# A change to a kernel

A Trainium2 kernel in Tile. Each change is traced through the code before it is run; then its result is given, and at the end why.

## The inputs

From the reference program:

~~~python
D_MODEL = 1024
BATCH = 1
SEQ = 512
DEPTH = 1
DEC_BATCH = 1
DEC_SEQ = 32
PAST_LEN = 512
CHUNK = 64
D_MIX = D_MODEL
RET_WIDTH = D_MIX // 2
RET_HEADS = 4
RET_DK = RET_WIDTH // RET_HEADS
RET_DV = RET_WIDTH // RET_HEADS
RET_ROPE_BASE = 10000.0
ATT_WIDTH = D_MIX - RET_WIDTH
ATT_HEADS = 8
ATT_DH = ATT_WIDTH // ATT_HEADS
ATT_ROT = ATT_DH // 4
IDX_HEADS = 8
IDX_DH = 64
IDX_ROT = IDX_DH // 4
TOPK_MAX = 256
ROPE_THETA = 500000.0
Q_BLOCK = 128
D_FF = 2816
LN_EPS = 1e-5
ALPHA = (2.0 * DEPTH) ** 0.25
BETA = (8.0 * DEPTH) ** -0.25
NEG = -1e30
IN_SIZES = (RET_WIDTH, RET_WIDTH, RET_HEADS * RET_DV, RET_HEADS * RET_DV,
            ATT_WIDTH, ATT_WIDTH, ATT_WIDTH, IDX_HEADS * IDX_DH, IDX_DH, IDX_HEADS)
IN_BETA = (1.0, 1.0, BETA, 1.0, 1.0, 1.0, BETA, 1.0, 1.0, 1.0)
D_IN = sum(IN_SIZES)
kernel_name = "hybrid_retention_dsa_streaming_encoder_step"
F32 = jnp.float32
_drawn_inputs = setup_inputs
def setup_inputs(seed: int = 0) -> dict:
    key = jax.random.key(seed)
    ks = jax.random.split(key, 32)
    nrm = jax.random.normal
    d_in_scale = jnp.asarray(np.concatenate([np.full((s,), b, np.float32) for s, b in zip(IN_SIZES, IN_BETA)]))
    return {
        'x_prompt': nrm(ks[0], (BATCH, SEQ, D_MODEL), F32),
        'x_sample': nrm(ks[1], (DEC_BATCH, DEC_SEQ, D_MODEL), F32),
        'c_prompt': nrm(ks[2], (BATCH, D_MODEL), F32),
        'c_sample': nrm(ks[3], (DEC_BATCH, D_MODEL), F32),
        'cache_k': nrm(ks[4], (DEPTH, DEC_BATCH, PAST_LEN, ATT_HEADS, ATT_DH), F32),
        'cache_v': nrm(ks[5], (DEPTH, DEC_BATCH, PAST_LEN, ATT_HEADS, ATT_DH), F32),
        'cache_idx_k': nrm(ks[6], (DEPTH, DEC_BATCH, PAST_LEN, IDX_DH), F32),
        'state_ret': nrm(ks[7], (DEPTH, DEC_BATCH, RET_HEADS, RET_DK, RET_DV), F32),
        'w_cond': nrm(ks[8], (DEPTH, D_MODEL, 9 * D_MODEL), F32) * (0.1 * D_MODEL ** -0.5),
        'b_cond': nrm(ks[9], (DEPTH, 9 * D_MODEL), F32) * 0.01,
        'ffn1_w_gate': nrm(ks[10], (DEPTH, D_MODEL, D_FF), F32) * D_MODEL ** -0.5,
        'ffn1_w_up': nrm(ks[11], (DEPTH, D_MODEL, D_FF), F32) * D_MODEL ** -0.5,
        'ffn1_w_down': nrm(ks[12], (DEPTH, D_FF, D_MODEL), F32) * (BETA * D_FF ** -0.5),
        'ln1_g': 1.0 + 0.02 * nrm(ks[13], (DEPTH, D_MODEL), F32),
        'ln1_b': 0.02 * nrm(ks[14], (DEPTH, D_MODEL), F32),
        'w_in': nrm(ks[15], (DEPTH, D_MODEL, D_IN), F32) * (D_MODEL ** -0.5) * d_in_scale,
        'w_out': nrm(ks[16], (DEPTH, D_MIX, D_MODEL), F32) * (BETA * D_MIX ** -0.5),
        'ln2_g': 1.0 + 0.02 * nrm(ks[17], (DEPTH, D_MODEL), F32),
        'ln2_b': 0.02 * nrm(ks[18], (DEPTH, D_MODEL), F32),
        'ffn2_w_gate': nrm(ks[19], (DEPTH, D_MODEL, D_FF), F32) * D_MODEL ** -0.5,
        'ffn2_w_up': nrm(ks[20], (DEPTH, D_MODEL, D_FF), F32) * D_MODEL ** -0.5,
        'ffn2_w_down': nrm(ks[21], (DEPTH, D_FF, D_MODEL), F32) * (BETA * D_FF ** -0.5),
        'ln3_g': 1.0 + 0.02 * nrm(ks[22], (DEPTH, D_MODEL), F32),
        'ln3_b': 0.02 * nrm(ks[23], (DEPTH, D_MODEL), F32),
    }
def setup_inputs(seed=0):
    import zlib
    import numpy as np
    out = dict(_drawn_inputs(seed))
    spreads = {}
    factors = {'ln2_g': 2.846, 'ln2_b': 2.875, 'ln3_g': 2.819, 'ln3_b': 2.91}
    for name, (base, spread) in spreads.items():
        noise = np.random.default_rng([zlib.crc32(name.encode()), seed]).standard_normal(out[name].shape)
        drawn = base * np.exp(spread * noise) if base else spread * noise
        out[name] = __import__('jax').numpy.asarray(drawn.astype(out[name].dtype))
    for name, factor in factors.items():
        out[name] = (out[name] * factor).astype(out[name].dtype)
    return out
~~~

## The kernel

This version passes the check below. Parts that the changes do not touch are left out, as marked.

~~~python
import math
from contextlib import ExitStack
import numpy as np
import concourse.bass as bass
import concourse.tile as tile
from concourse import mybir
from concourse._compat import with_exitstack
F32 = mybir.dt.float32
FR = mybir.dt.float32r
I32 = mybir.dt.int32
AF = mybir.ActivationFunctionType
ALU = mybir.AluOpType
NOSYNC = mybir.DependencyInfo(mybir.DependencyClass.NoSync, mybir.DependencyReason.DATA)
P = 128
D = 1024
ND = D // P
TP = 512
TS = 32
T = TP + TS
HT = T // 2
FF = 2816
NF = FF // P
ALPHA = 2.0 ** 0.25
EPS = 1e-5
NEG = -1e30
MARK = -3.4e38
GAM = [1.0 - 2.0 ** (-5.0 - h) for h in range(4)]
HALVES = ((0, HT), (HT, T))
SEGS = ((((0, HT), 0),), (((HT, TP), 0), ((TP, T), 1)))
DOWN_G = ((0, 8), (8, 15), (15, 22))
AHEAD = 3
@with_exitstack
def encoder_layer_kernel(ctx, tc, xT, cT, wc1, w_cond, b_condT, lnp, w_gu1, w_dn1, w_in, w_out, w_gu2, w_dn2,
                         ckT, cv, cikT, s0, cmat, ropes, dec, csm,
                         yT, akT, avT, ikT, st_p, st_s):
    nc = tc.nc
    ctx.enter_context(nc.allow_low_precision("operands are split exactly into two float32r parts"))
    const = ctx.enter_context(tc.tile_pool(name="const", bufs=1))
    up = ctx.enter_context(tc.tile_pool(name="up", bufs=34))
    wr = ctx.enter_context(tc.tile_pool(name="wr", bufs=3))
    wh = ctx.enter_context(tc.tile_pool(name="wh", bufs=4))
    sp = ctx.enter_context(tc.tile_pool(name="sp", bufs=4))
    sm = ctx.enter_context(tc.tile_pool(name="sm", bufs=4))
    pp = ctx.enter_context(tc.tile_pool(name="pp", bufs=4, space=bass.MemoryType.PSUM))
    def unit(name, dt=F32):
        return up.tile([P, 2, T], dt, name=name, tag="u")
    def scr(name, shape=None, dt=F32):
        return sp.tile(shape or [P, T], dt, name=name, tag="s", bufs=3)
    def half_scr(name, shape=None):
        return sp.tile(shape or [P, HT], F32, name=name, tag="t", bufs=4)
    def bank(tag, name):
        return pp.tile([P, 512], F32, name=name, tag=tag, bufs=dict(a=3, l=2, t=2, o=1)[tag])
    last = {}
    def ordered(kind, r):
        if kind in last:
            tc.add_manual_dep(r.ins, last[kind], NOSYNC, reason="order of issue")
        last[kind] = r.ins.name
    def load(*a):
        ordered("load", nc.sync.dma_start(*a))
    def mm(*a, **kw):
        ordered("pe", nc.tensor.matmul(*a, **kw))
    def turned(*a):
        ordered("pe", nc.tensor.transpose(*a))
# ... lines 64 to 66 left out
    def resume(job, base):
        n = next(job, None)
        if n is not None:
            jobs.append((base + n, job))
    def spawn(job):
        resume(job, now[0] + 1)
    def tick():
        now[0] += 1
        due = [j for t, j in jobs if t <= now[0]]
        jobs[:] = [x for x in jobs if x[0] > now[0]]
        for job in due:
            resume(job, now[0])
    c_sb = const.tile([P, ND, 2], F32, name="c_sb")
    load(c_sb, cT)
    cm = const.tile([P, 2 * P + 32], F32, name="cm")
    ident, ones, e0 = cm[:, 0:P], cm[:, P:2 * P], cm[:, 2 * P:]
    bc = const.tile([P, 72], F32, name="bc")
    modT = const.tile([P, 2, 72], F32, name="modT")
    lp = const.tile([P, 6, ND], F32, name="lp")
    cz = const.tile([P, ND, 32], F32, name="cz")
    nc.vector.memset(cz, 0.0)
    ct = const.tile([P, ND, 2], F32, name="ct")
    nc.scalar.activation(ct, c_sb, AF.Tanh, scale=0.5)
    nc.vector.tensor_scalar(ct, ct, 0.5, 0.5, op0=ALU.mult, op1=ALU.add)
    nc.vector.tensor_mul(cz[:, :, 0:2], ct, c_sb)
    def mod(r, m):
        return modT[:, r, 8 * m:8 * m + 8]
    def fetch_w(src, n, name):
        raw = wr.tile([P, ND, P], F32, name=f"wr_{name}", tag="wr")
        load(raw[:, :n, :], src)
        return raw
    def split_w(raw, n, name, lo_eng=None, pool=None, pin=False):
        if pool is None:
            hl = wh.tile([P, 2, ND, P], FR, name=f"wh_{name}", tag="wh")
            hi, lo = hl[:, 0], hl[:, 1]
        else:
            hi, lo = (pool.tile([P, ND, P], FR, name=f"wu_{name}", tag="u") for _ in range(2))
        c = nc.scalar.copy(hi[:, :n, :], raw[:, :n, :])
        if pin:
            tc.keep_in_program_order(c)
        (lo_eng or nc.gpsimd).tensor_tensor(lo[:, :n, :], raw[:, :n, :], hi[:, :n, :].bitcast(F32), op=ALU.subtract)
        return hi, lo
    def mm3(ps, hl, k, act, a, b, start, stop):
        hi, lo = hl
        mm(ps, hi[:, k, :], act[:, 0, a:b], start=start, stop=False)
        mm(ps, hi[:, k, :], act[:, 1, a:b], start=False, stop=False)
        mm(ps, lo[:, k, :], act[:, 0, a:b], start=False, stop=stop)
    stream = []
    split = []
    def ensure(n):
        while len(split) < n and stream:
            src, cnt, kw = stream.pop(0)
            split.append(split_w(fetch_w(src, cnt, "w"), cnt, "w", **kw))
    def next_w():
        ensure(1 + AHEAD)
        return split.pop(0)
    def queue_w(src, n=ND, **kw):
        stream.append((src, n, kw))
    def new_h(name):
        return [unit(f"{name}{d}", FR) for d in range(ND)]
    def k_outer(accs, act, i, step=2):
        a, b = HALVES[i]
        for k in range(ND):
            for hl, ps in accs:
                mm3(ps, hl, k, act[k], a, b, k == 0, k == ND - 1)
            if k % step == step - 1:
                tick()
    def ffn_mm(st, h, which, i):
        hls, banks = st
        if hls[which] is None:
            hls[which] = next_w()
        a, b = HALVES[i]
        ps = bank("a" if which == 0 else "lt"[i], f"gu{which}_{i}")[:, :HT]
        for k in range(ND):
            mm3(ps, hls[which], k, h[k], a, b, k == 0, k == ND - 1)
        banks[which, i] = ps
        tick()
    def ffn_act(st, hid, i):
        a, b = HALVES[i]
        pg, pu = st[1][0, i], st[1][1, i]
        t = half_scr("tnh")
        nc.scalar.activation(t, pg, AF.Tanh, scale=0.5)
        nc.vector.scalar_tensor_tensor(t, t, 1.0, pg, op0=ALU.add, op1=ALU.mult)
        nc.vector.tensor_tensor(t, t, pu, op=ALU.mult)
        nc.scalar.copy(hid[:, 0, a:b], t)
        nc.vector.tensor_tensor(hid[:, 1, a:b], t, hid[:, 0, a:b].bitcast(F32), op=ALU.subtract)
    def ffn_up(h, hid):
        st = [None, None], {}
        for which in range(2):
            for i in range(2):
                ffn_mm(st, h, which, i)
        for i in range(2):
            ffn_act(st, hid, i)
    def xv(xr, d):
        return xr[d // 2][:, d % 2, :]
    def proj_residual(act, xr, coef, order, finish, need=()):
        last = order[-1][2] - 1
        hls, banks, left = {}, {}, {}
        Q = scr("Q", [P, 2, HT])
        S = scr("S", [P, 2, HT])
        def shift(i):
            a, b = HALVES[i]
            Si, Qi = S[:, i], Q[:, i]
            nc.vector.tensor_add(Si, xv(xr, 0)[:, a:b], xv(xr, 1)[:, a:b])
            nc.vector.tensor_add(Si, Si, xv(xr, 2)[:, a:b])
            nc.vector.tensor_add(Si, Si, xv(xr, 3)[:, a:b])
            pr = sp.tile([P, HT], FR, name="shr", tag="t", bufs=4)
            nc.scalar.copy(pr, Si)
            yield 1
            pc = bank("t", "shp")
            mm(pc[:, :HT], onesr, pr, start=True, stop=True)
            c = half_scr("shc")
            nc.scalar.copy(c, pc[:, :HT])
            cb = c.unsqueeze(1).to_broadcast([P, 2, HT])
            for j in range(4):
                nc.vector.tensor_tensor(xr[j][:, :, a:b], xr[j][:, :, a:b], cb, op=ALU.subtract)
            nc.vector.scalar_tensor_tensor(Si, c, -4.0, Si, op0=ALU.mult, op1=ALU.add)
            for d in range(4):
                xe = xv(xr, d)[:, a:b]
                if d == 0:
                    nc.scalar.activation(Qi, xe, AF.Square)
                else:
                    t = half_scr("sq")
                    nc.scalar.activation(t, xe, AF.Square)
                    nc.vector.tensor_add(Qi, Qi, t)
            for d in waiting[i]:
                gather(d, i)
            waiting[i] = None
        waiting = [[], []]
        def gather(d, i):
            a, b = HALVES[i]
            x = xv(xr, d)
            t = half_scr("sq")
            nc.scalar.activation(t, x[:, a:b], AF.Square)
            nc.vector.tensor_add(S[:, i], S[:, i], x[:, a:b])
            nc.vector.tensor_add(Q[:, i], Q[:, i], t)
        for d, k0, k1, i in order:
            if (d, k0) not in hls:
                hl = next_w()
                hls.update({(d, k): (hl, k - k0) for k in range(k0, k1)})
            if (d, i) not in banks:
                banks[d, i] = bank("al"[i], f"dn{i}")
            a, b = HALVES[i]
            while i and not flags.issuperset(need):
                tick()
            ps = banks[d, i]
            for k in range(k0, k1):
                hl, e = hls[d, k]
                mm3(ps[:, :HT], hl, e, act[k], a, b, k == 0, k == last)
            if k1 - 1 < last:
                tick()
                continue
            x = xv(xr, d)
            for (sa, sb), r in SEGS[i]:
                nc.vector.scalar_tensor_tensor(x[:, sa:sb], ps[:, sa - a:sb - a], coef[r][:, d:d + 1], x[:, sa:sb],
                                               op0=ALU.mult, op1=ALU.add)
            if d == 3:
                spawn(shift(i))
            if d > 3:
                if waiting[i] is None:
                    gather(d, i)
                else:
                    waiting[i].append(d)
            if d == 7:
                spawn(finish(i, S, Q))
            tick()
    def ln_half(xr, S, Q, i):
        a, b = HALVES[i]
        pm = bank("t", "pm")
        mm(pm[:, :HT], ones, S[:, i], start=True, stop=True)
        pv = bank("t", "pv")
        mm(pv[:, :HT], ones, Q[:, i], start=True, stop=True)
        v, z = half_scr("lnv"), half_scr("lnz")
        y = sp.tile([P, HT], F32, name="lny", tag="rs", bufs=2)
        nc.scalar.activation(z, pm[:, :HT], AF.Square)
        nc.vector.scalar_tensor_tensor(v, pv[:, :HT], EPS, z, op0=ALU.add, op1=ALU.subtract)
        m = half_scr("lnm")
        nc.scalar.copy(m, pm[:, :HT])
        mean = m.unsqueeze(1).to_broadcast([P, 2, HT])
        for j in range(4):
            eng = nc.vector if j == 3 and i else nc.gpsimd
            eng.tensor_tensor(xr[j][:, :, a:b], xr[j][:, :, a:b], mean, op=ALU.subtract)
        rsqrt(v, y, z)
        return y
    def rsqrt(v, y, z):
        nc.vector.tensor_scalar(z, v.bitcast(I32), -2.0 ** -24, 0.5 * (127.0 - 0.043), op0=ALU.mult, op1=ALU.add)
        nc.scalar.activation(y, z, AF.Exp, scale=math.log(2.0))
        for f in (1.00017, 1.0):
            nc.vector.scalar_tensor_tensor(z, y, -0.5 * f, y, op0=ALU.mult, op1=ALU.mult)
            nc.vector.tensor_tensor(z, z, v, op=ALU.mult)
            nc.vector.scalar_tensor_tensor(y, z, 1.5 * f, y, op0=ALU.add, op1=ALU.mult)
    def ln_to_h(xr, G, B, name, first, gap):
        hn = []
        rs = [None, None]
        def finish(i, S, Q):
            yield 1
            rs[i] = ln_half(xr, S, Q, i)
            if i == 0:
                yield 3
                ensure(4)
                hn.extend(new_h(name))
            a0 = HALVES[i][0]
            for d in range(ND):
                if i == 0 and d == first:
                    yield gap
                x, h = xv(xr, d), hn[d]
                t = half_scr("ht")
                for (a, b), r in SEGS[i]:
                    u = t[:, a - a0:b - a0]
                    nc.vector.scalar_tensor_tensor(u, x[:, a:b], G[r][:, d:d + 1], rs[i][:, a - a0:b - a0],
                                                   op0=ALU.mult, op1=ALU.mult)
                    nc.scalar.activation(h[:, 0, a:b], u, AF.Identity, bias=B[r][:, d:d + 1])
                    nc.vector.scalar_tensor_tensor(h[:, 1, a:b], u, B[r][:, d:d + 1], h[:, 0, a:b].bitcast(F32),
                                                   op0=ALU.add, op1=ALU.subtract)
        return hn, rs, finish
    def residual_next(xr, rs, al, j):
        for i, (a, b) in enumerate(HALVES):
            rb = rs[i].unsqueeze(1).to_broadcast([P, 2, HT])
            tc.keep_in_program_order(nc.gpsimd.tensor_tensor(xr[j][:, :, a:b], xr[j][:, :, a:b], rb, op=ALU.mult))
        for d in (2 * j, 2 * j + 1):
            tc.keep_in_program_order(nc.scalar.activation(xv(xr, d), xv(xr, d), AF.Identity, bias=al[1][:, d:d + 1],
                                                          scale=al[0][:, d:d + 1]))
    def small(name):
        return const.tile([P, ND], F32, name=name)
    def mod_consts(n, msh, msc, lg, lb):
        G, B = [], []
        for r in range(2):
            g, bb = small(f"G{n}{r}"), small(f"B{n}{r}")
            nc.vector.tensor_scalar(g, mod(r, msc), 1.0, None, op0=ALU.add)
            nc.vector.tensor_mul(bb, g, lb)
            nc.vector.tensor_add(bb, bb, mod(r, msh))
            nc.vector.tensor_mul(g, g, lg)
            G.append(g)
            B.append(bb)
        return G, B
    def gate_coef(n, m, c):
        out = []
        for r in range(2):
            g = small(f"C{n}{r}")
            nc.vector.tensor_scalar(g, mod(r, m), c, c, op0=ALU.mult, op1=ALU.add)
            out.append(g)
        return out
    def alpha_ln(n, lg, lb):
        ag, ab = small(f"ag{n}"), small(f"ab{n}")
        nc.vector.tensor_scalar(ag, lg, ALPHA, None, op0=ALU.mult)
        nc.vector.tensor_scalar(ab, lb, ALPHA, None, op0=ALU.mult)
        return ag, ab
    DN = [(d, *g, i) for d in range(6) for g in DOWN_G for i in range(2)]
    DN += [(6, 0, 8, 0), (6, 0, 8, 1), (6, 8, 15, 0), (6, 8, 15, 1), (6, 15, 22, 0)]
    DN += [(7, *g, 0) for g in DOWN_G] + [(6, 15, 18, 1), (6, 18, 22, 1)] + [(7, *g, 1) for g in DOWN_G]
    OUT = [(d, 0, 8, i) for i in range(2) for d in range(ND)]
    def queue_ffn(w_gu, w_dn, f0):
        for f in range(f0, NF):
            for which in range(2):
                queue_w(w_gu[f, which])
        for d in range(ND):
            for k0, k1 in DOWN_G:
                queue_w(w_dn[d][:, k0:k1, :], k1 - k0)
    queue_ffn(w_gu1, w_dn1, 2)
    for c in range(4):
        queue_w(w_in[c], lo_eng=nc.gpsimd if c else nc.vector, pool=up)
    for c in [4] + [17 + hh + 4 * j for hh in range(4) for j in range(3)] + [
            5 + c + 4 * j for c in range(4) for j in range(3)] + [29, 30, 31, 32]:
        queue_w(w_in[c])
    for d in range(ND):
        queue_w(w_out[d], lo_eng=nc.vector if d % 2 else None, pool=up if d > 3 else None)
    for which in range(2):
        queue_w(w_gu2[0, which], pool=up)
    queue_ffn(w_gu2, w_dn2, 1)
    xr = [unit(f"xr{j}") for j in range(4)]
    h = new_h("h1_")
    g1 = const.tile([P, 2, ND], F32, name="g1")
    sts = [([None, None], {}) for _ in range(2)]
    ACC = ((0, 0, 0, "a"), (0, 0, 1, "a"), (0, 1, 0, "a"), (0, 1, 1, "o"), (1, 0, 0, "t"), (1, 0, 1, "t"), (1, 1, 0, "l"))
    done = [0] * len(ACC)
    def catch_up(n, top):
        f, which, i, tag = ACC[n]
        hls, banks = sts[f]
        a, b = HALVES[i]
        if top > done[n] and done[n] == 0:
            banks[which, i] = bank(tag, "gu_e")[:, :HT]
        while done[n] < top:
            k = done[n]
            mm3(banks[which, i], hls[which], k, h[k], a, b, k == 0, k == ND - 1)
            done[n] += 1
    wcs, raws = [], []
    for d in range(ND):
        for q in range(2):
            wcs.append(up.tile([P, 4, 256], F32, name="wc1", tag="u"))
# ... lines 356 to 364 left out
    def pinned(r):
        tc.keep_in_program_order(r)
    def c1_part(pc, d, q):
        w = wcs[2 * d + q]
        for k in range(4):
            for e in range(2):
                j = 2 * (k % 2) + e
                mm(pc[32 * j:32 * j + 32, 0:P], cz[:, 4 * q + k, :], w[:, k, P * e:P * e + P],
                   start=(q == 0 and k < 2), stop=(q == 1 and k > 1), tile_position=(0, 32 * j), skip_group_check=True)
    c1b = bank("l", "c1")
    for d in range(ND):
        pc = c1b[:, 2 * P * (d % 2):2 * P * (d % 2) + 2 * P]
        c1_part(pc, d, 0)
        c1_part(pc, d, 1)
        me = half_scr("me", [P, P])
        pinned(nc.scalar.copy(me, pc[:, 0:P]))
        if d in (0, 1, 2, 7):
            n = min(d, 3)
            sts[n // 2][0][n % 2] = split_w(raws[n], ND, "gu_e", nc.vector if n in (1, 2) else None,
                                            up if n < 2 else None, True)
        for n in range(2, len(ACC)):
            catch_up(n, d - (n // 2 if n < 6 else 8))
        turned(pc[:, P:2 * P], me, ident)
        v = pc[:, P:2 * P].rearrange("p (k e z) -> p k e z", k=2, z=32)
        m = modT[:, :, 0:16].rearrange("p r (e x) -> p e r x", e=2)[:, :, :, d]
        bb = bc[:, 0:16].rearrange("p (e x) -> p e x", e=2)[:, :, d:d + 1].to_broadcast([P, 2, 2])
        nc.vector.tensor_tensor(m, v[:, 0, :, 0:2], bb, op=ALU.add)
        nc.vector.tensor_tensor(m, v[:, 1, :, 0:2], m, op=ALU.add)
        nc.vector.tensor_scalar(g1[:, :, d:d + 1], modT[:, :, 8 + d:9 + d], 1.0, None, op0=ALU.add)
        x = xv(xr, d)
        for i in range(2):
            a0, b0 = HALVES[i]
            f = half_scr("hf")
            for (a, b), r in SEGS[i]:
                nc.vector.tensor_scalar(f[:, a - a0:b - a0], x[:, a:b], g1[:, r, d:d + 1], modT[:, r, d:d + 1],
                                        op0=ALU.mult, op1=ALU.add)
            pinned(nc.scalar.copy(h[d][:, 0, a0:b0], f))
            nc.vector.tensor_tensor(h[d][:, 1, a0:b0], f, h[d][:, 0, a0:b0].bitcast(F32), op=ALU.subtract)
        for n in range(2):
            catch_up(n, d)
    for top in (ND - 1, ND):
        for n in range(len(ACC)):
            catch_up(n, top)
    ensure(AHEAD)
    onesr = const.tile([P, P], FR, name="onesr")
    nc.vector.tensor_scalar(onesr, ones, 2.0, None, op0=ALU.mult)
# ... lines 411 to 428 left out
    def cond():
        for m in range(2, 9):
            acc = [up.tile([P, 1024], F32, name=f"ca{m}_{r}", tag="u") for r in range(2)]
            for d in range(ND):
                w = up.tile([P, 1024], F32, name=f"wc{m}_{d}", tag="u")
                load(w, w_cond[d * P:(d + 1) * P, 1024 * m:1024 * m + 1024])
                for r in range(2):
                    c = cz[:, d, r:r + 1]
                    if d == 0:
                        nc.vector.tensor_scalar(acc[r], w, c, None, op0=ALU.mult)
                    else:
                        nc.vector.scalar_tensor_tensor(acc[r], w, c, acc[r], op0=ALU.mult, op1=ALU.add)
                yield 1 if d % 4 < 3 else 2
            spawn(cond_done(m, acc))
    hid = []
    for f in range(NF):
        hid.append(unit("hid", FR))
        if f < 2:
            if f == 1:
                ffn_mm(sts[1], h, 1, 1)
            for i in range(2):
                ffn_act(sts[f], hid[f], i)
        else:
            ffn_up(h, hid[f])
        if f == 1:
            for j in range(4):
                nc.gpsimd.tensor_scalar(xr[j], xr[j], ALPHA, 0.0, op0=ALU.mult, op1=ALU.add)
            spawn(cond())
    C1 = gate_coef(1, 2, 0.25)
    al1 = alpha_ln(1, lp[:, 0, :], lp[:, 1, :])
    al2 = alpha_ln(2, lp[:, 2, :], lp[:, 3, :])
    G2, B2 = mod_consts(2, 3, 4, lp[:, 0, :], lp[:, 1, :])
    h, rs, fin = ln_to_h(xr, G2, B2, "h2_", 4, 1)
    proj_residual(hid, xr, C1, DN, fin)
    C2 = gate_coef(2, 5, 1.0)
    C3 = gate_coef(3, 8, 0.25)
    G3, B3 = mod_consts(3, 6, 7, lp[:, 2, :], lp[:, 3, :])
    xd = nc.dram_tensor("x_spill", [4, P, 2 * T], F32, kind="Internal").ap()
    def project(evac):
        hl = next_w()
        for i, (a, b) in enumerate(HALVES):
            ps = bank("a", "in")[:, :HT]
            for k in range(ND):
                mm3(ps, hl, k, h[k], a, b, k == 0, k == ND - 1)
            evac(ps, a, b)
            tick()
    SWAP = list(range(32))
    for q_ in range(8):
        SWAP[q_], SWAP[q_ + 8] = q_ + 8, q_
    def taken(name):
        zs = unit(name)
        def evac(ps, a, b):
            nc.scalar.copy(zs[:, 0, a:b], ps)
        return zs, evac
    def rope_start(zs, out):
        z, sw = zs[:, 0, :], zs[:, 1, :]
        nc.vector.stream_shuffle(sw, z, SWAP)
        nc.gpsimd.tensor_mul(sw, sw, tabA[:, 1, :])
        nc.vector.tensor_mul(out, z, tabA[:, 0, :])
    def rope_end(zs, out):
        nc.vector.tensor_add(out, out, zs[:, 1, :])
    def rope_partial(zs, out):
        rope_start(zs, out)
        rope_end(zs, out)
    def project_full(out):
        sw = scr("sw")
        def evac(ps, a, b):
            nc.scalar.copy(sw[0:64, a:b], ps[64:128])
            nc.scalar.copy(sw[64:128, a:b], ps[0:64])
            nc.vector.tensor_mul(out[:, a:b], ps, tabR[:, 0, a:b])
        project(evac)
        nc.gpsimd.tensor_mul(sw, sw, tabR[:, 1, :])
        nc.gpsimd.tensor_add(out, out, sw)
    def other(s):
        return slice(64 - 64 * s, 128 - 64 * s)
    def own(s):
        return slice(64 * s, 64 * s + 64)
    def stack(dst, src, s):
        nc.scalar.copy(dst[own(s)], src[own(s)])
        nc.vector.tensor_tensor(dst[other(s)], src[own(s)], dst[own(s)].bitcast(F32), op=ALU.subtract)
    def spread(hi, lo, src, s):
        nc.scalar.copy(hi[own(s)], src[own(s)])
        nc.scalar.copy(hi[other(s)], src[own(s)])
        nc.gpsimd.tensor_tensor(lo[own(s)], src[own(s)], hi[own(s)].bitcast(F32), op=ALU.subtract)
        nc.vector.tensor_tensor(lo[other(s)], src[own(s)], hi[own(s)].bitcast(F32), op=ALU.subtract)
    hls = [next_w() for c in range(4)]
    misc = unit("misc")
    cs = misc[:, 0, 0:276]
    load(cs, csm)
    gk = cs[:, 0:16]
    gks = cs[:, 16:20]
    gq = cs[:, 20:148]
    sel = cs[:, 148:276]
    iqz = misc[:, 0, 288:544]
    nc.gpsimd.memset(iqz, 0.0)
    cik = misc[:, 1, 0:512]
    load(cik, cikT)
# ... lines 526 to 530 left out
    for i, (a, b) in enumerate(HALVES):
        accs = [(hls[c], bank(("aaao", "lltt")[i][c], "in")[:, :HT]) for c in range(4)]
        k_outer(accs, h, i)
        for c, (_, ps) in enumerate(accs):
# ... lines 535 to 539 left out
    ISC = (8.0 ** -0.5) * (64.0 ** -0.5)
# ... lines 541 to 544 left out
    def head_weights():
        yield 0
        piw = bank("t", "piw")
        for t in range(4):
            turned(piw[:, t * P:(t + 1) * P], z[:, t * P:(t + 1) * P], ident)
        nc.vector.tensor_scalar(iw, piw.rearrange("p (t f) -> p t f", t=4)[:, :, 64:72], ISC, None, op0=ALU.mult)
        piw = bank("t", "piws")
        turned(piw[0:32, 0:P], z[:, TP:T], ident)
        for hh in range(8):
            j = hh % 4
            nc.vector.tensor_scalar(iws[32 * j:32 * j + 32, hh // 4:hh // 4 + 1], piw[0:32, 64 + hh:65 + hh], ISC,
                                    None, op0=ALU.mult)
    spawn(head_weights())
    iq = []
    def index_query(c, zs):
        q = scr("iqf")
        rope_partial(zs, q)
        st = unit("iqs", FR)
        for s in range(2):
            hh = 2 * c + s
            stack(st[:, s, 0:TP], q[:, 0:TP], s)
            nc.gpsimd.tensor_copy(iqz[own(s), 32 * hh:32 * hh + 32], q[own(s), TP:T])
        iq.append(st)
    zs4, ev4 = taken("zs")
    def queries():
        for c in range(4):
            index_query(c, (*zss[1:], zs4)[c])
            yield 1
        spawn(indexer())
# ... lines 574 to 577 left out
    def indexer():
# ... lines 579 to 582 left out
        for t in range(1, 4):
            L = P * (t + 1)
            acc = work[t]
            for hh in range(8):
                ps = bank("o" if hh % 2 else "l", "isc")
                lq = iq[hh // 2][:, hh % 2, t * P:(t + 1) * P]
                mm(ps[:, :L], lq, iks[:, 0, 0:L], start=True, stop=False)
                mm(ps[:, :L], lq, iks[:, 1, 0:L], start=False, stop=True)
                rl = scr("rl")
                nc.scalar.activation(rl[:, :L], ps[:, :L], AF.Relu)
                if hh == 0:
                    nc.vector.tensor_scalar(acc, rl[:, :L], iw[:, t, hh:hh + 1], None, op0=ALU.mult)
                else:
                    nc.vector.scalar_tensor_tensor(acc, rl[:, :L], iw[:, t, hh:hh + 1], acc, op0=ALU.mult,
                                                   op1=ALU.add)
# ... lines 598 to 618 left out
    def topk():
        for t, rate in ((1, 3), (2, 2), (3, 1), ('s', 1)):
# ... lines 621 to 623 left out
            for n in range(17 if t == 's' else 16):
                m8 = sm.tile([P, 8], F32, name="m8", tag="m8")
# ... lines 626 to 630 left out
            if t != 's':
                L = P * (t + 1)
# ... lines 633 to 636 left out
    def spill():
        yield 0
        for j in range(4):
            nc.sync.dma_start(xd[j], xr[j].rearrange("p a t -> p (a t)"))
    spawn(spill())
    def value_chunk(V, vsm, out, flag):
        z = scr("vz")
        def evac(ps, a, b):
            nc.scalar.copy(z[:, a:b], ps)
        def turn():
            yield 1
            pt = bank("t", "vt")
            for t in range(4):
                turned(pt[:, t * P:(t + 1) * P], z[:, t * P:(t + 1) * P], ident)
            nc.scalar.copy(V, pt)
            pt = bank("t", "vts")
            turned(pt[0:32, 0:P], z[:, TP:T], ident)
            nc.vector.tensor_copy(vsm, pt[0:32, 0:P])
            yield 1
            flags.add(flag)
# ... lines 657 to 659 left out
        spawn(turn())
    def wait_for(*need):
        while not flags.issuperset(need):
            yield 1
    load(tabR, ropes[1])
    ret = [unit(f"ret{j}") for j in range(2)]
    def retention(hh):
# ... lines 667 to 678 left out
        sa, sb = unit("rsA"), unit("rsB")
# ... lines 680 to 684 left out
        V = vu[:, 0, 0:512]
# ... lines 686 to 748 left out
    def head_norm(parts):
        n = len(parts)
        stt = sm.tile([P, n, 6], F32, name="bst", tag="bst")
        mv = sm.tile([P, n, 2], F32, name="bmv", tag="bmv")
        w = sm.tile([P, 3, n], F32, name="hnw", tag="hnw")
# ... lines 754 to 762 left out
    def softmax_rows(Pt, mx):
        nm = sm.tile([P, 1], F32, name="nm", tag="nm")
        nc.vector.tensor_scalar(nm, mx, -0.125, None, op0=ALU.mult)
        l = sm.tile([P, 1], F32, name="l", tag="l")
        nc.scalar.activation(Pt, Pt, AF.Exp, bias=nm, scale=0.125, accum_out=l)
        rl = sm.tile([P, 1], F32, name="rl", tag="rl")
        nc.vector.reciprocal(rl, l)
        nc.vector.tensor_scalar(Pt, Pt, rl, None, op0=ALU.mult)
    def masked(Pt, ps, bias, mx):
        nc.vector.tensor_tensor_reduce(out=Pt, in0=ps, in1=bias, scale=1.0, scalar=-3.0e38, op0=ALU.add, op1=ALU.max,
                                       accum_out=mx)
    Vs, stacks = {}, {}
    def pair_inputs(c):
# ... lines 776 to 778 left out
        V = unit("aV")
# ... lines 780 to 782 left out
        def keys(zs):
            rope_start(zs, k)
            yield 1
            rope_end(zs, k)
            nc.sync.dma_start(akT[c], k)
            yield 0
            for s in range(2):
                spread(st[1][:, s, 0:TP], st[2][:, s, 0:TP], k[:, 0:TP], s)
            nc.gpsimd.tensor_copy(kn, k[:, TP:T])
        def queries(zs):
            rope_start(zs, q)
            yield 1
            rope_end(zs, q)
            yield 0
            for s in range(2):
                stack(st[0][:, s, 0:TP], q[:, 0:TP], s)
            for s in range(2):
                nc.gpsimd.tensor_copy(qz[own(s), 32 * s:32 * s + 32], q[own(s), TP:T])
        for job in (keys, queries):
            zs, evac = taken("zs")
# ... lines 803 to 806 left out
        value_chunk(V[:, 0, 0:512], V[0:32, 1, 128:256], avT[c], ("pair", c))
    mixed = {}
    def mixed_part(m, src, a, b):
        nc.scalar.copy(mixed[m][:, 0, a:b], src)
        nc.vector.tensor_tensor(mixed[m][:, 1, a:b], src, mixed[m][:, 0, a:b].bitcast(F32), op=ALU.subtract)
    def sample_attention(g):
        yield from wait_for(("mask", 's'), ("pair", 2 * g + 1), ("att", 2 * g + 1))
        ck = unit("ck")
        load(ck[:, :, 0:512], ckT[2 * g:2 * g + 2].rearrange("c p t -> p c t"))
        cvt = up.tile([P, 4, 256], F32, name="cvt", tag="u")
        load(cvt, cv[g])
        yield 1
        ps, p2 = bank("l", "sl"), bank("l", "sl2")
# ... lines 820 to 828 left out
        mx = sm.tile([P, 2], F32, name="mx2", tag="mx2")
        masked(Pt[:, 0:512], ps, work['s'][:, 0:512], mx[:, 0:1])
        masked(Pt[:, 512:544], p2[:, 0:32], work['s'][:, 512:544], mx[:, 1:2])
        m = sm.tile([P, 1], F32, name="mxs", tag="mx")
# ... lines 833 to 839 left out
        PT = pu[:, 1, 0:512]
        nc.scalar.copy(PT, pt)
        PT2 = half_scr("PsT2", [P, P])
        nc.scalar.copy(PT2[0:32], pt2[0:32, 0:P])
        yield 1
        po = bank("l", "spo")
        for j in range(4):
            hh = 4 * g + j
            pc = po[64 * (j % 2):64 * (j % 2) + 64, 32 * (j // 2):32 * (j // 2) + 32]
            for t in range(4):
                mm(pc, cvt[:, t, 64 * j:64 * j + 64], PT[:, t * P + 32 * j:t * P + 32 * j + 32], start=(t == 0),
                   stop=False, skip_group_check=True)
            v = Vs[hh // 2][0:32, 1, 128 + 64 * (j % 2):192 + 64 * (j % 2)]
            mm(pc, v, PT2[0:32, 32 * j:32 * j + 32], start=False, stop=True, skip_group_check=True)
        for e in range(2):
            mixed_part(4 + 2 * g + e, po[:, 32 * e:32 * e + 32], TP, T)
        flags.add(("sample", g))
    def attention():
        tiles = [(c, t) for c in range(4) for t in range(4)]
        pipe = [None] * 3
        pus, outs = {}, {}
        def logits(c, t):
            L = P * (t + 1)
            qs, kh, kl = stacks[c]
            for s in range(2):
                ps = bank("l", "lg")
                lq = qs[:, s, t * P:(t + 1) * P]
                mm(ps[:, :L], lq, kh[:, s, 0:L], start=True, stop=False)
                mm(ps[:, :L], lq, kl[:, s, 0:L], start=False, stop=True)
                pu = unit("Pu")
                mx = sm.tile([P, 1], F32, name="mx", tag="mx")
# ... lines 871 to 873 left out
        def turn(c, t):
            L = P * (t + 1)
            for s in range(2):
                pu = pus[c, t, s]
                pt = bank("t", "pt")
                for kt in range(t + 1):
                    turned(pt[:, kt * P:(kt + 1) * P], pu[:, 0, kt * P:(kt + 1) * P], ident)
                nc.scalar.copy(pu[:, 1, :L], pt[:, :L])
        def values(c, t):
            if t == 0:
                outs[c] = bank("o", "po")
                mixed[4 + c] = unit("mx", FR)
            po, V = outs[c], Vs[c][:, 0, 0:512]
            for s in range(2):
# ... lines 888 to 897 left out
        while tiles or any(pipe):
            item = None
            if tiles and flags.issuperset([("pair", tiles[0][0]), ("mask", tiles[0][1])]):
                item = tiles.pop(0)
            if pipe[2]:
# ... lines 903 to 916 left out
    def reload():
        for j in range(4):
            load(xr[j].rearrange("p a t -> p (a t)"), xd[j])
        yield 3
        for j in range(4):
            residual_next(xr, rs1, al1, j)
            yield 1
    rs1 = rs
    for hh in range(4):
        mixed[hh] = unit("mx", FR)
        if hh == 0:
            xr = [unit(f"xq{j}") for j in range(4)]
# ... lines 929 to 931 left out
        def gated(ps, a, b):
            t = half_scr("rgt")
            nc.scalar.activation(t, ps, AF.Tanh, scale=0.5)
            nc.vector.scalar_tensor_tensor(t, t, 1.0, ps, op0=ALU.add, op1=ALU.mult)
            nc.vector.tensor_mul(t, t, rt[:, a:b])
            mixed_part(hh, t, a, b)
        project(gated)
    while ("att0", 3) not in flags:
        tick()
    h, rs, fin = ln_to_h(xr, G3, B3, "h3_", 3, 4)
    proj_residual(mixed, xr, C2, OUT, fin, [("sample", 1)])
    hid = [unit("hid", FR), unit("hid", FR)]
    sts = [([next_w(), next_w()], {}) for f in range(2)]
    for i in range(2):
        for f in range(2):
            for which in range(2):
                sts[f][1][which, i] = bank(("aaao", "lltt")[i][2 * f + which], "gu_e")[:, :HT]
        k_outer([(sts[f][0][w], sts[f][1][w, i]) for f in range(2) for w in range(2)], h, i)
        for f in range(2):
            ffn_act(sts[f], hid[f], i)
    def residual():
        yield 2
        for j in range(4):
            residual_next(xr, rs, al2, j)
            yield 1
    spawn(residual())
    for f in range(2, NF):
        hid.append(unit("hid", FR))
        ffn_up(h, hid[f])
    def finish_out(i, S, Q):
        a, b = HALVES[i]
        if i == 0:
            yield 1
        y = ln_half(xr, S, Q, i)
        yb = y.unsqueeze(1).to_broadcast([P, 2, HT])
        xs = [xr[j][:, :, a:b] for j in range(4)]
        for j in range(4):
            (nc.gpsimd if j == 3 else nc.vector).tensor_tensor(xs[j], xs[j], yb, op=ALU.mult)
        for d in range(ND):
            x = xs[d // 2][:, d % 2]
            g, bb = lp[:, 4, d:d + 1], lp[:, 5, d:d + 1]
            if d in ((5, 7), (3, 5, 7))[i]:
                r = nc.vector.tensor_scalar(x, x, g, bb, op0=ALU.mult, op1=ALU.add)
            else:
                r = nc.scalar.activation(x, x, AF.Identity, bias=bb, scale=g)
            tc.keep_in_program_order(r)
            if d < 2:
                nc.sync.dma_start(yT[d][:, a:b], x)
            elif d % 2:
                nc.sync.dma_start(yT[d - 1:d + 1].rearrange("d p t -> p d t")[:, :, a:b], xs[d // 2])
    proj_residual(hid, xr, C3, DN, finish_out)
    while jobs:
        tick()
_OUTS = [((ND, P, T), "float32"), ((4, P, T), "float32"), ((4, P, T), "float32"), ((64, T), "float32"),
         ((4, P, P), "float32"), ((4, P, P), "float32")]
def _rope_tables():
    f = np.float32
    pos = np.arange(T, dtype=f)
    out = np.zeros((2, P, 2, T), f)
    def cs(rot, base):
        inv = (f(1.0) / (f(base) ** (np.arange(0, rot, 2, dtype=f) / f(rot)))).astype(f)
        ang = pos[:, None] * inv[None, :]
        return np.cos(ang).T, np.sin(ang).T
    c, s = cs(16, 500000.0)
    out[0, :, 0, :] = 1.0
    for r0 in (0, 64):
        out[0, r0:r0 + 8, 0], out[0, r0 + 8:r0 + 16, 0] = c, c
        out[0, r0:r0 + 8, 1], out[0, r0 + 8:r0 + 16, 1] = -s, s
    c, s = cs(128, 10000.0)
    out[1, 0:64, 0], out[1, 64:128, 0] = c, c
    out[1, 0:64, 1], out[1, 64:128, 1] = -s, s
    return out
def _consts():
    m = np.arange(P)
# ... lines 1006 to 1014 left out
    for h in range(4):
# ... lines 1016 to 1018 left out
        csm[:, 20 + 32 * h:52 + 32 * h] = g[h] ** (np.arange(32)[None, :] + 1)
    return cmat, dec.astype(np.float32), csm.astype(np.float32)
def _in_columns():
    r = np.arange
    ik, iw = r(4096, 4160), r(4160, 4168)
    cols = [np.concatenate([ik, iw, ik[:56]])]
    for base in (3584, 2560, 2048, 3072, 0, 512, 1024, 1536):
        cols += [r(base + P * c, base + P * c + P) for c in range(4)]
    return cols
def kernel(x_prompt, x_sample, c_prompt, c_sample, cache_k, cache_v, cache_idx_k, state_ret,
           w_cond, b_cond, ffn1_w_gate, ffn1_w_up, ffn1_w_down, ln1_g, ln1_b, w_in, w_out, ln2_g, ln2_b,
           ffn2_w_gate, ffn2_w_up, ffn2_w_down, ln3_g, ln3_b):
    import concourse.bacc as _bacc
    from concourse.bass_utils import run_bass_kernel_spmd as _run
    A = np.asarray
    cmat, dec, csm = _consts()
    def blocks(w):
        w = A(w)
        k, n = w.shape[0] // P, w.shape[1] // P
        return w.reshape(k, P, n, P).transpose(2, 1, 0, 3)
    def gate_up(g, u):
        return np.stack([blocks(g[0]), blocks(u[0])], axis=1)
    win, wc = A(w_in)[0], A(w_cond)[0]
    ins = {
# ... lines 1043 to 1051 left out
        "w_out": blocks(A(w_out)[0]),
        "w_gu2": gate_up(A(ffn2_w_gate), A(ffn2_w_up)),
        "w_dn2": blocks(A(ffn2_w_down)[0]),
        "ckT": A(cache_k)[0, 0].reshape(512, 512).T.reshape(4, P, 512),
        "cv": A(cache_v)[0, 0].reshape(4, P, 2, 256).transpose(2, 1, 0, 3),
        "cikT": np.concatenate([A(cache_idx_k)[0, 0].T] * 2, 0),
        "s0": A(state_ret)[0, 0],
        "cmat": cmat, "ropes": _rope_tables(), "dec": dec, "csm": csm,
    }
    nc = _bacc.Bacc("TRN2", target_bir_lowering=False, num_devices=1)
    arrays, args = {}, []
    for name, a in ins.items():
        a = np.ascontiguousarray(a)
        arrays[f"in_{name}"] = a
        args.append(nc.dram_tensor(f"in_{name}", a.shape, mybir.dt.from_np(a.dtype), kind="ExternalInput").ap())
    for i, (shape, dtype) in enumerate(_OUTS):
        args.append(nc.dram_tensor(f"out_{i}", shape, mybir.dt.from_np(np.dtype(dtype)), kind="ExternalOutput").ap())
    with tile.TileContext(nc) as tc:
        encoder_layer_kernel(tc, *args)
# ... lines 1071 to 1076 left out
    c = np.ascontiguousarray
    return (c(y[:TP][None]), c(y[TP:][None]), c(k[:, :, :TP]), c(v[:, :, :TP]), c(ik[:, :, :TP]),
            c(sp_[None, None]), c(k[:, :, TP:]), c(v[:, :, TP:]), c(ik[:, :, TP:]), c(ss_[None, None]))
~~~

## The check

Each version is built for the chip and then run in the instruction-level simulator with its race detector on. The run must end, and the outputs must be finite and agree with the reference within bounds. A version can fail by a data race, a semaphore race, a deadlock, NaN or inf, wrong values, a read of memory that it has not written, or a refusal by the build. The simulator fills memory that was never written with NaN and refuses most reads of bytes that still belong to an earlier tile. Tile gives a tile its slot at its first write; tiles of one tag take their slots in the order in which the code first writes them, while other ready work may be reordered; a deadlock over slots is found when the kernel is built.

## Change 1, to the kernel above

~~~diff
--- before.py
+++ after.py
@@ -38,7 +38,7 @@
     const = ctx.enter_context(tc.tile_pool(name="const", bufs=1))
     up = ctx.enter_context(tc.tile_pool(name="up", bufs=34))
     wr = ctx.enter_context(tc.tile_pool(name="wr", bufs=3))
-    wh = ctx.enter_context(tc.tile_pool(name="wh", bufs=4))
+    wh = ctx.enter_context(tc.tile_pool(name="wh", bufs=5))
     sp = ctx.enter_context(tc.tile_pool(name="sp", bufs=4))
     sm = ctx.enter_context(tc.tile_pool(name="sm", bufs=4))
     pp = ctx.enter_context(tc.tile_pool(name="pp", bufs=4, space=bass.MemoryType.PSUM))
@@ -117,8 +117,8 @@
         while len(split) < n and stream:
             src, cnt, kw = stream.pop(0)
             split.append(split_w(fetch_w(src, cnt, "w"), cnt, "w", **kw))
-    def next_w():
-        ensure(1 + AHEAD)
+    def next_w(ahead=AHEAD):
+        ensure(1 + ahead)
         return split.pop(0)
     def queue_w(src, n=ND, **kw):
         stream.append((src, n, kw))
@@ -159,7 +159,7 @@
             ffn_act(st, hid, i)
     def xv(xr, d):
         return xr[d // 2][:, d % 2, :]
-    def proj_residual(act, xr, coef, order, finish, need=()):
+    def proj_residual(act, xr, coef, order, finish, need=(), ahead={}):
         last = order[-1][2] - 1
         hls, banks, left = {}, {}, {}
         Q = scr("Q", [P, 2, HT])
@@ -202,7 +202,7 @@
             nc.vector.tensor_add(Q[:, i], Q[:, i], t)
         for d, k0, k1, i in order:
             if (d, k0) not in hls:
-                hl = next_w()
+                hl = next_w(ahead.get((d, k0), AHEAD))
                 hls.update({(d, k): (hl, k - k0) for k in range(k0, k1)})
             if (d, i) not in banks:
                 banks[d, i] = bank("al"[i], f"dn{i}")
@@ -217,9 +217,10 @@
                 tick()
                 continue
             x = xv(xr, d)
-            for (sa, sb), r in SEGS[i]:
-                nc.vector.scalar_tensor_tensor(x[:, sa:sb], ps[:, sa - a:sb - a], coef[r][:, d:d + 1], x[:, sa:sb],
-                                               op0=ALU.mult, op1=ALU.add)
+            with tc.high_priority():
+                for (sa, sb), r in SEGS[i]:
+                    nc.vector.scalar_tensor_tensor(x[:, sa:sb], ps[:, sa - a:sb - a], coef[r][:, d:d + 1],
+                                                   x[:, sa:sb], op0=ALU.mult, op1=ALU.add)
             if d == 3:
                 spawn(shift(i))
             if d > 3:
@@ -236,18 +237,27 @@
         mm(pm[:, :HT], ones, S[:, i], start=True, stop=True)
         pv = bank("t", "pv")
         mm(pv[:, :HT], ones, Q[:, i], start=True, stop=True)
-        v, z = half_scr("lnv"), half_scr("lnz")
+        z = half_scr("lnz")
         y = sp.tile([P, HT], F32, name="lny", tag="rs", bufs=2)
         nc.scalar.activation(z, pm[:, :HT], AF.Square)
-        nc.vector.scalar_tensor_tensor(v, pv[:, :HT], EPS, z, op0=ALU.add, op1=ALU.subtract)
         m = half_scr("lnm")
         nc.scalar.copy(m, pm[:, :HT])
-        mean = m.unsqueeze(1).to_broadcast([P, 2, HT])
-        for j in range(4):
-            eng = nc.vector if j == 3 and i else nc.gpsimd
-            eng.tensor_tensor(xr[j][:, :, a:b], xr[j][:, :, a:b], mean, op=ALU.subtract)
-        rsqrt(v, y, z)
-        return y
+        def centre(j, mean=m):
+            x = xr[j][:, :, a:b]
+            nc.vector.tensor_tensor(x, x, mean[:, :HT].unsqueeze(1).to_broadcast([P, 2, HT]), op=ALU.subtract)
+        q = 0.375 + 35.0 / 128.0 * 9e-4
+        v = pv[:, :HT]
+        nc.vector.scalar_tensor_tensor(v, v, EPS, z, op0=ALU.add, op1=ALU.subtract)
+        nc.vector.tensor_scalar(z, v.bitcast(I32), -2.0 ** -24, 0.5 * (127.0 - 0.043), op0=ALU.mult, op1=ALU.add)
+        nc.scalar.activation(y, z, AF.Exp, scale=math.log(2.0))
+        centre(0, pm)
+        nc.vector.scalar_tensor_tensor(v, y, -1.0, v, op0=ALU.mult, op1=ALU.mult)
+        nc.vector.tensor_tensor(z, v, y, op=ALU.mult)
+        nc.vector.scalar_tensor_tensor(v, z, 3.0 + 3.2 * q, z, op0=ALU.add, op1=ALU.mult)
+        nc.vector.scalar_tensor_tensor(v, v, 4.6 + 6.4 * q, z, op0=ALU.add, op1=ALU.mult)
+        nc.scalar.mul(y, y, 0.3125)
+        nc.vector.scalar_tensor_tensor(y, v, 5.8 + 3.2 * q, y, op0=ALU.add, op1=ALU.mult)
+        return y, centre
     def rsqrt(v, y, z):
         nc.vector.tensor_scalar(z, v.bitcast(I32), -2.0 ** -24, 0.5 * (127.0 - 0.043), op0=ALU.mult, op1=ALU.add)
         nc.scalar.activation(y, z, AF.Exp, scale=math.log(2.0))
@@ -260,15 +270,16 @@
         rs = [None, None]
         def finish(i, S, Q):
             yield 1
-            rs[i] = ln_half(xr, S, Q, i)
+            rs[i], centre = ln_half(xr, S, Q, i)
             if i == 0:
                 yield 3
-                ensure(4)
                 hn.extend(new_h(name))
             a0 = HALVES[i][0]
             for d in range(ND):
                 if i == 0 and d == first:
                     yield gap
+                if d % 2 == 0 and d:
+                    centre(d // 2)
                 x, h = xv(xr, d), hn[d]
                 t = half_scr("ht")
                 for (a, b), r in SEGS[i]:
@@ -312,8 +323,8 @@
         nc.vector.tensor_scalar(ab, lb, ALPHA, None, op0=ALU.mult)
         return ag, ab
     DN = [(d, *g, i) for d in range(6) for g in DOWN_G for i in range(2)]
-    DN += [(6, 0, 8, 0), (6, 0, 8, 1), (6, 8, 15, 0), (6, 8, 15, 1), (6, 15, 22, 0)]
-    DN += [(7, *g, 0) for g in DOWN_G] + [(6, 15, 18, 1), (6, 18, 22, 1)] + [(7, *g, 1) for g in DOWN_G]
+    DN += [(6, 0, 8, 0), (6, 0, 8, 1), (6, 8, 15, 0), (6, 15, 22, 0)] + [(7, *g, 0) for g in DOWN_G]
+    DN += [(6, *g, 1) for g in ((8, 12), (12, 15), (15, 18), (18, 22))] + [(7, *g, 1) for g in DOWN_G]
     OUT = [(d, 0, 8, i) for i in range(2) for d in range(ND)]
     def queue_ffn(w_gu, w_dn, f0):
         for f in range(f0, NF):
@@ -332,7 +343,9 @@
         queue_w(w_out[d], lo_eng=nc.vector if d % 2 else None, pool=up if d > 3 else None)
     for which in range(2):
         queue_w(w_gu2[0, which], pool=up)
-    queue_ffn(w_gu2, w_dn2, 1)
+    queue_w(w_gu2[1, 0])
+    queue_w(w_gu2[1, 1], pool=up)
+    queue_ffn(w_gu2, w_dn2, 2)
     xr = [unit(f"xr{j}") for j in range(4)]
     h = new_h("h1_")
     g1 = const.tile([P, 2, ND], F32, name="g1")
@@ -459,7 +472,7 @@
     al2 = alpha_ln(2, lp[:, 2, :], lp[:, 3, :])
     G2, B2 = mod_consts(2, 3, 4, lp[:, 0, :], lp[:, 1, :])
     h, rs, fin = ln_to_h(xr, G2, B2, "h2_", 4, 1)
-    proj_residual(hid, xr, C1, DN, fin)
+    proj_residual(hid, xr, C1, DN, fin, ahead={(6, 15): 7, (7, 0): 6, (7, 8): 5, (7, 15): 4})
     C2 = gate_coef(2, 5, 1.0)
     C3 = gate_coef(3, 8, 0.25)
     G3, B3 = mod_consts(3, 6, 7, lp[:, 2, :], lp[:, 3, :])
@@ -511,7 +524,7 @@
         nc.scalar.copy(hi[other(s)], src[own(s)])
         nc.gpsimd.tensor_tensor(lo[own(s)], src[own(s)], hi[own(s)].bitcast(F32), op=ALU.subtract)
         nc.vector.tensor_tensor(lo[other(s)], src[own(s)], hi[own(s)].bitcast(F32), op=ALU.subtract)
-    hls = [next_w() for c in range(4)]
+    hls = [next_w(0) for c in range(4)]
     misc = unit("misc")
     cs = misc[:, 0, 0:276]
     load(cs, csm)
@@ -939,9 +952,9 @@
     while ("att0", 3) not in flags:
         tick()
     h, rs, fin = ln_to_h(xr, G3, B3, "h3_", 3, 4)
-    proj_residual(mixed, xr, C2, OUT, fin, [("sample", 1)])
+    proj_residual(mixed, xr, C2, OUT, fin, [("sample", 1)], ahead={(d, 0): min(5, 11 - d) for d in range(ND)})
     hid = [unit("hid", FR), unit("hid", FR)]
-    sts = [([next_w(), next_w()], {}) for f in range(2)]
+    sts = [([next_w(0), next_w(0)], {}) for f in range(2)]
     for i in range(2):
         for f in range(2):
             for which in range(2):
@@ -962,11 +975,13 @@
         a, b = HALVES[i]
         if i == 0:
             yield 1
-        y = ln_half(xr, S, Q, i)
+        y, centre = ln_half(xr, S, Q, i)
         yb = y.unsqueeze(1).to_broadcast([P, 2, HT])
         xs = [xr[j][:, :, a:b] for j in range(4)]
         for j in range(4):
-            (nc.gpsimd if j == 3 else nc.vector).tensor_tensor(xs[j], xs[j], yb, op=ALU.mult)
+            if j:
+                centre(j)
+            nc.vector.tensor_tensor(xs[j], xs[j], yb, op=ALU.mult)
         for d in range(ND):
             x = xs[d // 2][:, d % 2]
             g, bb = lp[:, 4, d:d + 1], lp[:, 5, d:d + 1]
@@ -1058,7 +1073,7 @@
         "s0": A(state_ret)[0, 0],
         "cmat": cmat, "ropes": _rope_tables(), "dec": dec, "csm": csm,
     }
-    nc = _bacc.Bacc("TRN2", target_bir_lowering=False, num_devices=1)
+    nc = _bacc.Bacc("TRN2", target_bir_lowering=False, num_devices=1, dynamic_dma_scratch_size=1024)
     arrays, args = {}, []
     for name, a in ins.items():
         a = np.ascontiguousarray(a)
~~~

### Trace

**1. Hunks in order.**
- `wh` bufs 4→5, each slot 2·8·128·4 = 8192 B.
- `next_w` and `proj_residual` take `ahead`.
- The residual evacuation goes under `tc.high_priority()`.
- `ln_half` computes the variance in PSUM bank `pv` (tag t) and replaces `rsqrt` by a cubic. Centring moves into `centre`, on DVE, reading `pm` or `m` (SBUF tag t).
- `finish` drops `ensure(4)` and calls `centre(d // 2)`.
- The tail of `DN` is reordered.
- `w_gu2[1,1]` moves to pool `up`.
- `ahead` tables and `next_w(0)` at four call sites.
- `finish_out` calls `centre(j)`, with all multiplies on DVE.
- DMA scratch becomes 1024 B.

**2. Space, bytes per partition.** `up` 34·4352 = 147968, `wr` 12288, `wh` 40960, `sp` 6528+4352+2176 = 13056, printed `const` about 4500. The sum is about 218800, plus the small `sm` tags. The Trainium skill, "SBUF — State Buffer", gives 224 KiB active less the descriptor scratch: 229376−1024 = 228352. The earlier total was at most 229376−16384 = 212992, so the new total is at most 221184, which leaves over 7 KiB. The scratch serves GpSimd-issued DMAs, and every printed DMA is `nc.sync.dma_start`. The Trainium skill does not say anything of `dynamic_dma_scratch_size` or `high_priority`.

**3. Operands in `ln_half`.** Does a DVE instruction take two PSUM tensors? The Trainium skill, "PSUM — Partial Sum Buffer", allows one PSUM tensor input, reads of any dtype and 4-byte writes.
- `(v, v, EPS, z)`: v in PSUM, z in SBUF.
- `v.bitcast(I32)`: a read only.
- `centre(0, pm)`: x in SBUF, pm in PSUM.
- `(v, y, -1.0, v)`, `(z, v, y)`, `(v, v, …, z)`, `(y, v, …, y)`: one PSUM input each.
- `(v, z, …, z)`: none.

All writes are fp32 and GpSimd gets no PSUM operand. ScalarE reads `pm` (Square, copy) and DVE reads it in `centre(0, pm)`; both name one tile, and Tile serialises two engines on one bank of a tensor. The next matmul into a t bank in `ln_half` or `shift` has `start=True` and overwrites what DVE left.

**4. The cubic.** `v = -y·var`, then `z = -var·y²`. Put e = 1+z. The code forms 0.3125·(z³+(3+3.2q)z²+(4.6+6.4q)z+5.8+3.2q). Expanding 0.3125·(e³+3.2q·e²+1.6e+3.2) in z gives 3+3.2q, 3+6.4q+1.6 and 1+3.2q+4.8, the same three coefficients. That is 1+e/2+q·e²+5e³/16, the series of (1−e)^(−1/2). The log2 error of var·y² is ±0.043, so |e| ≤ 0.043·ln2 ≈ 0.03. The dropped term is 35/128·e⁴ ≈ 2·10⁻⁷, and q shrinks it further. `nc.scalar.mul(y, y, 0.3125)` follows both reads of the unscaled y and precedes the last line, all on one tracked tile. The accuracy is at fp32 rounding.

**5. Deferred centring.** Is x read before it is centred? d=0,1 use `centre(0, pm)`. d=2, 4 and 6 call `centre(1..3)` before reading `xv(xr, d)`. Let N be the tick count when `finish(0)` is spawned.
- First call: `ln_half` at N+2, d 0..3 at N+5, the rest at N+6. Seven entries follow, ending at N+8.
- `OUT` call: N+2, N+5, N+9. Eight entries follow, so the last tick is at least N+9.
- `finish(1)` runs whole at the first tick of `k_outer` half 0, before half 1 of h is read, and before `spill` or `residual` is spawned.

Work in between touches columns 272:544 only. `finish_out` centres j=1..3 before each multiply.

**6. New `DN` indices.** `(6,8,15,0)` fills `hls[6, 8..14]` and `(6,15,22,0)` fills 15..21, so `(6,8,12,1)`, `(6,12,15,1)` and `(6,18,22,1)` fetch nothing. Bank (6,1) sees k 0..7, 8..11, 12..14, 15..17, 18..21, with start at 0 and stop at 21. Tag l holds (6,1) and (7,1), two of 2. Tag a holds (6,0) then (7,0).

**7. `wh` slots in `DN`.** After `(7,15,22,0)` the weights (6,8), (6,15), (7,0), (7,8), (7,15) all await half 1: five tiles, five slots. Weight (6,0) was released by `(6,0,8,1)`, earlier on PE. Is a sixth requested? At (6,15), `ensure(8)` covers four down weights and `w_in[0..3]`, which have `pool=up`. `ensure(7)`, `(6)` and `(5)` find exactly 7, 6 and 5 queued. The four `next_w(0)` only pop. In the last call the stream is empty by then, so five is the peak.

**8. `up` slots there.** xr 4 + hid 22 + 8 for `w_in` = 34. `hn[0]` is traced at N+5, before `(7,0,8,1)`, which frees hid 0..7. Does that matmul group need anything stuck behind `hn`? It needs weight (7,0), already split, and the second l bank, freed by the evacuation of (5,1). The `sq` tile of `gather(6,1)` is traced before the `ht` tiles. `gather(7,1)` comes after them and feeds no matmul before `(7,15,22,1)`. The waits form a chain without a loop. The removed `ensure(4)` is covered by `ensure(8)`.

**9. `OUT` prefetch.** d=0 `ensure(6)` reaches `w_out[5]`. d=1 adds 6, d=2 adds 7, d=3 `gu2[0,0]`, d=4 `gu2[0,1]`, d=5 `gu2[1,0]`, d=6 `gu2[1,1]`. At d=7, `ensure(5)` finds five. `wh` then holds `w_out[0..3]` and `gu2[1,0]`, five of 5. `up` holds xr 4, mixed 8, `w_out[4..7]` 8 and `gu2` 6, which is 26, and 34 with `hn`. If attention tiles remain, the late `hn` tiles wait for `w_out[4]`, freed by `(4,0,8,1)`. The flag timing of `attention` and parts of `sample_attention` are left out. The four pops give gu2 (0,0), (0,1), (1,0), (1,1), and `queue_ffn(…, 2)` continues at f=2.

**10. SBUF tag t, 4 slots.** `lnv` is gone, and `m` now lives until `centre(3)`. At N+5 in `OUT`: m, plus `ht` for d=0..2. `pr` of `shift(1)` is written before these and is freed by its matmul. `shc` needs a slot next. `ht` d=0 frees one as soon as `hn[0]` has a slot, and step 9 leaves eight beside the 26. `centre(2)` and `centre(3)` need no new tile. PSUM tag t holds `pm` and `pv` only inside `ln_half`, and no line there needs a third bank.

**11. Priority.** `high_priority` wraps instructions whose operands are unchanged tiles, so their data dependencies stand as traced.

**12. Forecast.** No printed line gives a fault. The tightest places are the five-of-five `wh` counts, closed by `bufs=5` with `ahead={(6, 15): 7, …}` and `min(5, 11 - d)`. The riskiest new access is DVE reading `pm` beside ScalarE in `centre(0, pm)`, closed by both naming the tile from `pm = bank("t", "pm")`. The remaining risks are a slot deadlock in `up` through the attention lines left out, then a refusal over the two new builder options. A pass is expected.

Verdict before the run: it passes the check (chance of passing: 82 in 100).

### Result

The version passed the check. It also gave the right result on a Trainium2 chip.

## Why change 1 passed

A near version was refused by the build:

~~~text
AssertionError: scalar_tensor_tensor: in0 and in1 cannot both be in PSUM; an instruction reads at most one non-scalar input from PSUM (copy one to SBUF first)
  line 78, in tick: resume(job, now[0])
  line 68, in resume: n = next(job, None)
  line 273, in finish: rs[i], centre = ln_half(xr, S, Q, i)
  line 256, in ln_half: nc.vector.scalar_tensor_tensor(z, v, 3.0 + 3.2 * q, v, op0=ALU.add, op1=ALU.mult)
~~~

From that version to this one:

~~~diff
--- before.py
+++ after.py
@@ -253,7 +253,7 @@
         centre(0, pm)
         nc.vector.scalar_tensor_tensor(v, y, -1.0, v, op0=ALU.mult, op1=ALU.mult)
-        nc.vector.tensor_tensor(v, v, y, op=ALU.mult)
-        nc.vector.scalar_tensor_tensor(z, v, 3.0 + 3.2 * q, v, op0=ALU.add, op1=ALU.mult)
-        nc.vector.scalar_tensor_tensor(v, z, 4.6 + 6.4 * q, v, op0=ALU.add, op1=ALU.mult)
+        nc.vector.tensor_tensor(z, v, y, op=ALU.mult)
+        nc.vector.scalar_tensor_tensor(v, z, 3.0 + 3.2 * q, z, op0=ALU.add, op1=ALU.mult)
+        nc.vector.scalar_tensor_tensor(v, v, 4.6 + 6.4 * q, z, op0=ALU.add, op1=ALU.mult)
         nc.scalar.mul(y, y, 0.3125)
         nc.vector.scalar_tensor_tensor(y, v, 5.8 + 3.2 * q, y, op0=ALU.add, op1=ALU.mult)
~~~

The most fragile place is the cubic in `ln_half`, because the change moves the variance into PSUM with `v = pv[:, :HT]`. The rule comes from the build's message: an instruction reads at most one non-scalar input from PSUM. The Trainium skill, "PSUM — Partial Sum Buffer", agrees, and adds that trn2 reads a second such input as zeros without an error.

The line that keeps the rule is `nc.vector.tensor_tensor(z, v, y, op=ALU.mult)`. It puts −var·y² into `z`, an SBUF tile from `half_scr("lnz")`. That term is needed twice in the first Horner step, and `(v, z, 3.0 + 3.2 * q, z)` then has no PSUM input. The next step, `(v, v, 4.6 + 6.4 * q, z)`, has one; `v` as output does not count.

The near version wrote the product back into `v`, so `scalar_tensor_tensor(z, v, 3.0 + 3.2 * q, v, ...)` had `v` as both in0 and in1. The message names that line, and the build refused it. The arithmetic of the two versions is the same; only the memory of the operand differs.

The old code kept `v` in SBUF as `lnv`, so `rsqrt` never met the rule.

The trace in hindsight. The forecast was right. Step 3 decided it: it applied the one-PSUM-input rule to each DVE line and found `(v, z, …, z)` with none and the other lines with one.

Step 4 is right to its rounding and only slightly low in "|e| ≤ 0.043·ln2 ≈ 0.03": the value is 0.0303, since 2^0.043 − 1 = 0.0303 against 0.0298 for the linear form. The dropped term remains about 2·10⁻⁷. Step 2 overstates its margin a little: 228352 − 221184 = 7168 B is exactly 7 KiB, so its bound leaves at least 7 KiB, not "over 7 KiB".

Steps 9 and 10 rested on left-out attention lines for the `up` count, and steps 2 and 11 on undocumented options. The build accepted `dynamic_dma_scratch_size=1024` and `tc.high_priority()` and found no slot deadlock in `wh`, `up` or tag t, which settles those doubts.

To carry over. When a change moves an elementwise temporary from SBUF into a PSUM bank, list in0 and in1 of every VectorE instruction that names it and count the PSUM tensor inputs. The same PSUM tile given twice counts as two.
